# A change to a kernel

A Trainium2 kernel in raw Bass. Each change is traced through the code before it is run; then its result is given, and at the end why.

## The inputs

From the reference program:

~~~python
D_MODEL = 1024
BATCH = 1
SEQ = 1024
DEPTH = 2
DEC_BATCH = 8
DEC_SEQ = 1
PAST_LEN = 4096
PAGE_SIZE = 128
HEAD_DIM = 64
ROT_DIM = HEAD_DIM // 4
ROPE_THETA = 500000.0
DILATED_GROUPS = ((128, 1), (512, 4), (2048, 16))
N_GROUPS_A = len(DILATED_GROUPS)
N_HEADS_A = D_MODEL // HEAD_DIM
N_HEADS_B = D_MODEL // HEAD_DIM
N_KV_HEADS_B = 2
GQA_B = N_HEADS_B // N_KV_HEADS_B
WINDOW_B = 128
BLOCK_B = 128
D_FF = 2816
CONV_W = 3
N_MIXERS = 2
N_LAYERS_A = (DEPTH + 1) // 2
N_LAYERS_B = DEPTH // 2
ALPHA = (2.0 * DEPTH) ** 0.25
BETA = (8.0 * DEPTH) ** -0.25
LN_EPS = 1e-5
NEG_INF = -1e30
SCALE = 1.0 / math.sqrt(HEAD_DIM)
kernel_name = "hybrid_dilated_swa_sink_convffn_step"
~~~

The reference program's inputs, by name, type and shape:

~~~text
x_prompt: float32 [1, 1024, 1024]
x_sample: float32 [8, 1, 1024]
cache_a1: float32 [1, 8, 2, 128, 16, 64]
cache_a2: float32 [1, 8, 2, 512, 16, 64]
cache_a3: float32 [1, 8, 2, 2048, 16, 64]
cache_b: float32 [1, 8, 2, 128, 2, 64]
state_ffn: float32 [2, 8, 2, 2816]
w_qkv_a: float32 [1, 1024, 9216]
w_o_a: float32 [1, 1024, 1024]
w_qkv_b: float32 [1, 1024, 1280]
b_qkv_b: float32 [1, 1280]
sinks_b: float32 [1, 16]
w_o_b: float32 [1, 1024, 1024]
b_o_b: float32 [1, 1024]
w_up: float32 [2, 1024, 5632]
conv_w: float32 [2, 3, 2816]
conv_b: float32 [2, 2816]
w_down: float32 [2, 2816, 1024]
ln_g: float32 [2, 2, 1024]
ln_b: float32 [2, 2, 1024]
~~~

## The kernel

This version passes the check below. Parts that the changes do not touch are left out, as marked.

~~~python
import math
from contextlib import ExitStack
import numpy as np
import concourse.bass as bass
from concourse import mybir
F32 = mybir.dt.float32
F32R = mybir.dt.float32r
ALU = mybir.AluOpType
ACT = mybir.ActivationFunctionType
AX_X = mybir.AxisListType.X
P = 128
D = 1024
SEQ = 1024
NS = 8
T = SEQ + NS
PAST = 4096
HD = 64
# ... lines 18 to 21 left out
NG = len(GROUPS)
DIL = [d for _, d in GROUPS]
NKV_B = 2
# ... lines 25 to 30 left out
KT = D // P
PAIRS = NH // 2
QT = SEQ // P
# ... lines 34 to 36 left out
CW = 352
KEYS = 128
# ... lines 39 to 59 left out
def span(i, n):
    return slice(i, i + n) if isinstance(i, int) else bass.ds(i, n)
# ... lines 62 to 83 left out
SUPER = QT // 2
# ... lines 85 to 95 left out
def mixer_a(nc, x_hi, x_lo, dram, s_roll):
    ctx = ExitStack()
    sems = []
    with ctx:
# ... lines 100 to 115 left out
        rot = sb("rot", [P, CW])
        qp = sb("qp", [P, 2, CW])
# ... lines 118 to 129 left out
        qs, ks = (sb(name, [P, NG, PAIRS, NS]) for name in ("qs", "ks"))
# ... lines 131 to 150 left out
        s_shuf, s_t1, s_t2, s_qp, s_kqhi, s_kqlo = (sem(x) for x in ("shuf", "t1", "t2", "qp", "kqhi", "kqlo"))
        kq_out = [sem("kq_out0"), sem("kq_out1")]
# ... lines 153 to 157 left out
        s_rep, s_lst, s_lcp = (sem(x) for x in ("replicas", "last_stats", "last_copied"))
        s_dcon, s_dvs, s_ddiag, s_qz, s_gz, s_qbd, s_key, s_val = (
            sem("d_" + x) for x in ("con", "vs", "diag", "qz", "gz", "qbd", "key", "val"))
        s_dmin, s_dexp, s_dstep, s_dnorm, s_dtr, s_dpts, s_dn, s_dfin, s_dpn, s_dom, s_dot = (
            sem("d_" + x) for x in ("min", "exp", "step", "norm", "tr", "pts", "dn", "fin", "pn", "om", "ot"))
        ring = [raw[:, 0]] + [units_kv[:, k] for k in (0, 2, 4, 5, 6, 7, 1, 3, 8, 9, 10, 11)]
        RD = len(ring)
        d_in = [sem(f"d_unit{i}") for i in range(RD)]
        qbd = [x.rearrange("p (b m c) -> p b m c", b=NS, m=KT) for x in (
            cos[:, 0:NS * KT * 16], sin[:, 0:NS * KT * 16], raw[:, 1].rearrange("p a b -> p (a b)"))]
        flat = ev[:, :, :].rearrange("p a b -> p (a b)")
# ... lines 169 to 175 stand in the diff
        copies1 = [o[:, 0, 1 + w, 0:512].rearrange("p (b x i) -> p b x i", b=2, i=32) for w in range(2)]
        copies2 = [o[:, 0, 1 + w, 512:768].rearrange("p (x e) -> p x e", x=16) for w in range(2)]
        last_bank = x_bank, pt_bank[0]
        probs = vt[:, 0:2 * NG * (KEYS + 1)].rearrange("p (h c) -> p h c", h=2)
        dn = vt[:, 776:968].rearrange("p (h g m s) -> p h g m s", h=2, g=NG, m=PAIRS)
        turned_sp = sp[:, :, :, :, :].rearrange("p a b c d -> p (a b c d)")
        pts = turned_sp[:, 0:768].rearrange("p (h g r) -> p h g r", h=2, g=NG)
        pn = turned_sp[:, 768:960].rearrange("p (g m s) -> p g m s", g=NG, m=PAIRS)
        ot, ot2 = (turned_sp[:, a:a + 64].rearrange("p (m s) -> p m s", m=PAIRS) for a in (960, 1024))
        om = [cos[:, 0:D], sin[:, 0:D]]
        diag = raw[:, 1].rearrange("p a b -> p (a b)")
        key_bank, v_banks = gb, (s_bank, pt_bank)
        kc = KEYS + 1
        units = [("k", g, b) for g in range(NG) for b in range(NS)]
        units += [("v", g, b) for half in range(2) for g in range(NG) for b in range(4 * half, 4 * half + 4)]
        fours = len(units) // 8
        before, slot_of, loads = [], [], []
        for i in range(len(units)):
            before.append(None if i < 9 or 16 <= i < 20 else i - 9 if i < 16 else i - RD)
            slot_of.append(i if i < 9 else i - 7 if before[i] is None else slot_of[before[i]])
            loads.append(1 if before[i] is None else loads[before[i]] + 1)
        NI = PAIRS * NG
        NB = NI * 3
        NU = NI * SUPER
        def steps(body):
            for u in range(-SUPER, NU + 2):
                body(u, u // SUPER, u % SUPER)
        def attends(u):
            return 0 <= u < NU
        def projects(i):
            return i + 1 < NI
        def pair_group(i):
            return divmod(i, NG)
        def merged(i, s):
            q, g = pair_group(i)
            if not 0 <= i < NI or q == 0 or g == 0 or s < 2:
                return None
            return q, 4 * (g - 1) + 2 * (s - 2)
        def stats_due(i, s):
            q, g = pair_group(i)
            return q if 0 <= i < NI and q > 0 and g == 0 and s == 2 else None
        def first_key(u, j):
            i, s = divmod(u, SUPER)
# ... lines 219 to 237 left out
        def store_merged(queue, p, tiles=slice(0, QT)):
            cols = slice(tiles.start * P, tiles.stop * P)
            need(queue, s_fbr, 8 * p + tiles.stop)
            queue.dma_start(dram["o_scr"][p * P:(p + 1) * P, cols], o[:, p % 2, 0, cols]).then_inc(s_oout, 16)
# ... lines 242 to 244 left out
        def _(sp_e):
# ... lines 246 to 257 left out
            sp_e.dma_start(vt[0:HD, 0:QT * P], dram["sel"]).then_inc(s_const, 16)
# ... lines 259 to 263 left out
            def load_unit(i):
                kind, g, b = units[i]
                slot, prior = slot_of[i], before[i]
# ... lines 267 to 270 left out
                elif i < 7:
                    sp_e.wait_ge(s_scores, 4 * (NU - SUPER))
                elif i < 9:
                    sp_e.wait_ge(s_gemm, 3 * NB)
                elif prior is None:
                    sp_e.wait_ge(s_scores, 4 * NU)
# ... lines 277 to 280 left out
                if kind == "k":
                    sp_e.dma_start(ring[slot], dram["k_dec0"][g * NS + b]).then_inc(d_in[slot], 16)
                else:
                    src = dram[f"cache{g}"][b, 1].rearrange("(k s) f -> k s f", s=DIL[g])[:, 0, :]
                    sp_e.dma_start(ring[slot], src.rearrange("k (a f) -> k a f", a=KT)).then_inc(d_in[slot], 16)
            def store_turned(i1, r):
                q1, g1 = pair_group(i1)
                off, width = CHUNKS[r % 3]
                if r < 3:
                    need(sp_e, s_qp, 6 * i1 + r + 1)
                    sp_e.dma_start(dram["kT"][g1][q1 * P:(q1 + 1) * P, off:off + width], qp[:, r % 2, 0:width]
                                   ).then_inc(kq_out[r % 2], 16)
            def body(u, i, s):
                q, g = pair_group(i)
                if attends(u):
                    roll(u)
                    if s == 0:
                        need(sp_e, s_evac, 9 * (i + 1))
# ... lines 299 to 305 stand in the diff
                        store_turned(i + 1, r)
                if u == NU - SUPER - 1:
                    for k in range(1, 7):
                        load_unit(k)
                if stats_due(i, s):
                    send_stats(sp_e, stats_due(i, s))
                    fetch_stats(sp_e, stats_due(i, s), s_srin, 0, 1)
                if attends(u) and q >= 2 and g == 0 and s == 1:
                    store_merged(sp_e, q - 2)
            steps(body)
            for k in range(7, len(units) // 2 + RD):
# ... lines 317 to 327 left out
            sp_e.wait_ge(s_vout, 16 * NI)
            sp_e.wait_ge(kq_out[0], 32 * NI)
            sp_e.wait_ge(kq_out[1], 16 * NI)
        @block.scalar
        def _(act):
# ... lines 333 to 351 left out
            def exponentials(u):
                i, s = divmod(u, SUPER)
# ... lines 354 to 362 left out
            def evacuate_o(u):
                i, s = divmod(u, SUPER)
# ... lines 365 to 368 left out
                for h in range(2):
                    rows = slice(HD * h, HD * h + HD)
                    src = pv_bank[rows, :].rearrange("p (i x q) -> p i x q", i=2, x=2)[:, :, h, :]
                    last = act.copy(pair_tokens(o[rows, q % 2, g, 0:SEQ], g, s), pair_shape(src, g))
                last.then_inc(s_oev, 1)
            def high_probs(u):
                need(act, s_pv, 2 * u)
                for j in range(2):
                    c0 = 2 * first_key(u, j)
                    need(act, s_ptr, 2 * u + j + 1)
                    act.copy(pt_hi[:, j, c0:], pt_bank[j][:, c0:]).then_inc(s_pthi, 1)
# ... lines 380 to 383 left out
            def high_turned(i1, r):
# ... lines 385 to 389 left out
                if r % 3 == 2:
                    act.copy((ks, qs)[r // 3][:, g1, i1 // NG, :], qp[:, r % 2, n:width])
                act.copy(class_tiles(kq_hi[i1 % 2][:, r // 3, :], g1)[:, :, a:b],
                         class_major(qp[:, r % 2, 0:n], g1)).then_inc(s_kqhi, 1)
# ... lines 394 to 414 left out
            def body(u, i, s):
# ... lines 416 to 420 left out
                if u == NU + 1:
# ... lines 422 to 443 left out
            for half in range(2):
                act.wait_ge(s_dmin, half + 1)
                act.activation(probs[:, half, :], key_bank[half][:, 0:NG * kc], ACT.Exp, scale=-1.0,
# ... lines 447 to 450 left out
            for half in range(2):
                store_merged(act, PAIRS - 1, slice(4 * half, 4 * half + 4))
        @block.gpsimd
        def _(pool):
# ... lines 455 to 457 left out
            def turn(i1, r):
# ... lines 459 to 463 left out
                need(pool, kq_out[r % 2], (32, 16)[r % 2] * i1 + (0, 0, 16, 16, 32, 16)[r])
                pool.tensor_tensor(qp[:, r % 2, 0:width], ev[:, r % 2, 0:width], cos[:, off:off + width],
                                   ALU.mult).then_inc(s_t2, 1)
                need(pool, s_t1, k + 1)
                need(pool, s_t2, k + 1)
                pool.tensor_tensor(qp[:, r % 2, 0:width], rot[:, 0:width], qp[:, r % 2, 0:width],
# ... lines 470 to 475 left out
                pool.tensor_tensor(lo, class_major(qp[:, r % 2, 0:n], g1), f32(hi), ALU.subtract).then_inc(s_kqlo, 1)
            pool.memset(vt[HD:P, 0:QT * P], 0.0).then_inc(s_zero, 1)
# ... lines 478 to 487 left out
            steps(body)
            pool.wait_ge(s_wlo, NB)
            pool.memset(qbd[2], 0.0).then_inc(s_qz, 1)
            pool.wait_ge(s_t2, 6 * NI)
            pool.memset(qbd[0], 0.0).then_inc(s_qz, 1)
            pool.wait_ge(s_t1, 6 * NI)
            pool.memset(qbd[1], 0.0).then_inc(s_qz, 1)
            pool.wait_ge(s_kqhi, 6 * NI)
            pool.wait_ge(s_qz, NG)
            for g in range(NG):
                for h in range(2):
# ... lines 499 to 504 stand in the diff
                pool.dma_start(dst, dram[name]).then_inc(s_dcon, 16)
            pool.wait_ge(s_vout, 16 * NI)
            for g in range(NG):
                pool.dma_start(vs[:, g], dram["vT"][g].rearrange("(m p) s -> p m s", p=P)[:, :, SEQ:T]).then_inc(s_dvs, 16)
        @block.vector
        def _(dve):
            swap = [i ^ (ROT // 2) if i < ROT else i for i in range(32)]
            for i in range(KT):
                dve.wait_ge(s_xhi, i + 1)
                dve.tensor_tensor(x_lo[:, i, :], o[:, (i % 6) // NG, i % NG, :], f32(x_hi[:, i, :]),
                                  ALU.subtract).then_inc(s_xlo, 1)
# ... lines 516 to 538 left out
            def factors(q):
# ... lines 540 to 543 left out
                for g in range(NG):
                    last = dve.tensor_tensor(plain(dd[:, g, :], g), plain(mw[:, g, :], g), natural(den, g), ALU.mult)
# ... lines 546 to 549 left out
                for g in range(NG):
                    last = dve.tensor_tensor(fw[:, g, :], mw[:, g, :], mt[:, :], ALU.mult)
# ... lines 552 to 555 left out
            def replicate_stats(w):
                if w == 0:
                    dve.wait_ge(s_dcon, 64)
                    dve.wait_ge(s_fbr, 8 * (PAIRS - 1))
                    dve.wait_ge(s_masked, 4 * NU)
                else:
                    dve.wait_ge(s_probs, 4 * NU)
                cols = st[:, (PAIRS - 1) % 2, 48 * w:48 * w + 48]
                dve.tensor_tensor(copies1[w],
                                  cols[:, 16:32].rearrange("p (x b) -> p b x", b=2).unsqueeze(3).broadcast_to((P, 2, 8, 32)),
                                  only1.unsqueeze(1).unsqueeze(1).broadcast_to((P, 2, 8, 32)), ALU.mult)
                dve.tensor_tensor(copies2[w], cols[:, 32:48].unsqueeze(2).broadcast_to((P, 16, 16)),
                                  only2.unsqueeze(1).broadcast_to((P, 16, 16)), ALU.mult).then_inc(s_rep, 1)
            def merge_tile(q, j):
                p, k = q - 1, 8 * (q - 1) + j
                if j == 0:
                    need(dve, s_oev, NG * SUPER * q)
                need(dve, s_fb, k + 1)
                need(dve, s_fbr, k)
                dve.tensor_tensor(fbm[:, :, :], x_bank[:, 0:NG * P].rearrange("p (g t) -> p g t", g=NG),
                                  o[:, p % 2, :, j * P:(j + 1) * P], ALU.mult).then_inc(s_fbm, 1)
# ... lines 577 to 579 left out
            def mask_scores(u):
                i, s = divmod(u, SUPER)
# ... lines 582 to 593 left out
            def low_probs(u):
                for j in range(2):
                    c0 = 2 * first_key(u, j)
                    need(dve, s_pthi, 2 * u + j + 1)
                    dve.tensor_tensor(pt_lo[:, j, c0:], pt_bank[j][:, c0:], f32(pt_hi[:, j, c0:]),
# ... lines 599 to 604 left out
            def turn(i1, r):
# ... lines 606 to 609 left out
                dve.stream_shuffle(rot[:, 0:width], ev[:, r % 2, 0:width], mask=swap).then_inc(s_shuf, 1)
                need(dve, s_shuf, k + 1)
                dve.tensor_tensor(rot[:, 0:width], rot[:, 0:width], sin[:, off:off + width], ALU.mult).then_inc(s_t1, 1)
            def body(u, i, s):
                q, g = pair_group(i)
                i0, s0 = divmod(u - 1, SUPER)
# ... lines 616 to 619 left out
                if u == NU - SUPER:
# ... lines 621 to 643 left out
            def clear_keys():
                dve.wait_ge(s_evac, 9 * NI)
                for half in range(2):
                    dve.memset(key_bank[half][:, 0:NG * kc], 0.0).then_inc(s_gz, 1)
            def smallest(half):
                dve.wait_ge(s_dcon, 64)
# ... lines 650 to 652 left out
            def normalise(half):
# ... lines 654 to 656 left out
                dve.tensor_scalar(probs[:, half, :], probs[:, half, :], den[:, col], None, ALU.mult).then_inc(s_dnorm, 1)
# ... lines 658 to 672 left out
            def own_heads(half):
# ... lines 674 to 676 left out
                for x in range(2):
                    cols = slice(512 * x, 512 * x + 512)
# ... lines 679 to 699 left out
        def _(pe):
# ... lines 701 to 705 left out
            def spread_stats(w):
                pe.wait_ge(s_rep, w + 1)
                if w == 0:
                    pe.wait_ge(s_dcon, 64)
                    pe.wait_ge(s_fbm, 8 * (PAIRS - 1))
                else:
                    pe.wait_ge(s_ptlo, 2 * NU)
                to = last_bank[w]
                pe.transpose(to[0:16, 0:P], st[:, (PAIRS - 1) % 2, 48 * w:48 * w + 16], ident[:, :])
                for h in range(2):
                    for b in range(2):
                        pe.matmul(to[0:16, P:2 * P], rows1[:, h, b, :],
                                  copies1[w][:, b, 4 * h:4 * h + 4, :].rearrange("p c i -> p (c i)"),
                                  start=(h + b == 0), stop=(h + b == 2))
                for h in range(2):
                    last = pe.matmul(to[0:16, 2 * P:3 * P], rows2[:, h, :],
# ... lines 722 to 724 left out
            def spread_factors(q, j):
                if j == 0:
                    need(pe, s_f, q)
                if j in (0, 4):
                    need(pe, s_vlo, 2 * min(NG * q + 2 + j // 4, NI))
# ... lines 730 to 732 left out
            def scores(u):
                i, s = divmod(u, SUPER)
                if s == 0:
                    need(pe, s_kqlo, 6 * (i + 1))
# ... lines 737 to 739 left out
                for j in range(2):
                    t, w0 = 2 * s + j, first_key(u, j)
                    for h in range(2):
                        rows = slice(HD * h, HD * h + HD)
                        q_cols, k_cols = slice(t * P, (t + 1) * P), slice((t - 1) * P + w0, (t + 1) * P)
                        product(pe, s_bank[h][:, 2 * P * j + w0:2 * P * (j + 1)],
                                kq_hi[i % 2][rows, 1, q_cols], kq_lo[i % 2][rows, 1, q_cols],
                                kq_hi[i % 2][rows, 0, k_cols], kq_lo[i % 2][rows, 0, k_cols],
                                True, True).then_inc(s_scores, 1)
            def weigh_values(u):
                i, s = divmod(u, SUPER)
# ... lines 751 to 753 left out
                for j in range(2):
                    need(pe, s_ptlo, 2 * u + j + 1)
                    b0 = first_key(u, j) // P
                    for b in range(b0, 2):
                        kt = 2 * s + j - 1 + b
                        cols = slice(b * 2 * P, (b + 1) * 2 * P)
                        last = product(pe, pv_bank[:, 2 * P * j:2 * P * (j + 1)], v_hi[:, kt, :], v_lo[:, kt, :],
                                       pt_hi[:, j, cols], pt_lo[:, j, cols], b == b0, b == 1)
# ... lines 762 to 796 left out
            def body(u, i, s):
                if attends(u):
                    scores(u)
                if u == NU + 1:
# ... lines 801 to 803 left out
                if u == NU + 1:
# ... lines 805 to 816 left out
                elif u >= NU - SUPER:
                    key_four(u - (NU - SUPER))
                if merged(i, s):
                    spread_factors(merged(i, s)[0], merged(i, s)[1] + 1)
            def arrived(i):
                for j in range(4):
                    pe.wait_ge(d_in[slot_of[i + j]], 16 * loads[i + j])
            def key_four(n):
                i, (_, g, b0) = 4 * n, units[4 * n]
                half = b0 // 4
                if n == 0:
                    pe.wait_ge(s_qbd, 1)
# ... lines 829 to 842 stand in the diff
                for g in range(NG):
                    k = half * NG + g
                    need(pe, s_dpts, k - 1)
                    if k == 0:
                        pe.wait_ge(s_oev, NU)
                    pe.transpose((pv_bank, gb[0])[k % 2][:, 0:P], probs[:, half, g * kc:g * kc + KEYS], ident[:, :]
                                 ).then_inc(s_dtr, 1)
            def value_four(n):
                i, (_, g, b0) = 4 * n + len(units) // 2, units[4 * n + len(units) // 2]
                half = b0 // 4
                arrived(i)
                if n % NG == 0:
                    pe.wait_ge(s_dpts, NG * (half + 1))
                if n == 0:
                    pe.wait_ge(s_masked, 4 * NU)
                if n == NG:
                    pe.wait_ge(s_ptlo, 2 * NU)
                    pe.wait_ge(s_lcp, 2)
                for x in range(2):
                    for j in range(4):
                        rows = slice(32 * j, 32 * j + 32)
                        rhs = ring[slot_of[i + j]].rearrange("p a b -> p (a b)")[:, 512 * x:512 * x + 512]
                        last = pe.matmul(v_banks[half][x][rows, :], pts[:, half, g, rows], rhs, start=(g == 0),
                                         stop=(g == NG - 1), tile_position=(0, 32 * j))
                last.then_inc(s_val, 1)
            def spread_own():
                pe.wait_ge(s_dn, 1)
                for half in range(2):
                    for g in range(NG):
                        dst = gb[1][:, g * PAIRS * NS:(g + 1) * PAIRS * NS].rearrange("p (m s) -> p m s", s=NS)
                        last = pe.matmul(dst[:, :, 4 * half:4 * half + 4], sel_h, dn[:, half, g], start=True, stop=True)
                last.then_inc(s_dfin, 1)
            def gather_heads(half):
                pe.wait_ge(s_dom, half + 1)
                dst = pv_bank[:, 0:PAIRS * NS].rearrange("p (m s) -> p m s", s=NS)
# ... lines 878 to 907 left out
RING = 3
# ... lines 909 to 942 left out
        for what, k, at in NORM:
# ... lines 944 to 946 left out
    views, at = {}, 0
# ... lines 948 to 952 left out
def trunk(nc, x_hi, x_lo, banks, ring, zb, dram, layer):
# ... lines 954 to 958 left out
    with ctx:
# ... lines 960 to 989 left out
        s_ze, s_zx, s_z, s_add, s_rows = (sem(x) for x in ("ze", "zx", "z", "add", "rows"))
# ... lines 991 to 1095 left out
        def _(act):
            def split(b):
                cols = slice(0, pieces(b) * P)
                act.wait_ge(w_in[b % RING], 16 * (b // RING + 1))
                need(act, s_blk, b - RING + 1)
                act.copy(w_hi[:, b % RING, cols], raw[:, b % RING, cols]).then_inc(s_whi, 1)
# ... lines 1102 to 1193 left out
        def _(pool):
# ... lines 1195 to 1197 left out
            def split(b):
                cols = slice(0, pieces(b) * P)
                pool.wait_ge(s_whi, b + 1)
                pool.tensor_tensor(w_lo[:, b % RING, cols], raw[:, b % RING, cols],
                                   f32(w_hi[:, b % RING, cols]), ALU.subtract).then_inc(s_wlo[0], 1)
# ... lines 1203 to 1219 left out
            def norm(stage, what, k):
                n, zp, part = CHUNKS[stage % NCH][1], stage % 2, stage // NCH
                if what == "affine" and stored(stage) and stage == N_STAGES - 1:
                    m = 2 * k + 1
                    pool.wait_ge(s_norm, 4 * stage + k + 1)
                    pool.tensor_scalar(z[zp][:, m, 0:n], z[zp][:, m, 0:n], ln[:, part, 0, m:m + 1],
                                       ln[:, part, 1, m:m + 1], ALU.mult, ALU.add).then_inc(s_yodd, 1)
                if what == "affine" and not stored(stage):
                    for m in (2 * k, 2 * k + 1):
                        pool.wait_ge(s_xhi, KT * stage + m + 1)
                        pool.tensor_scalar(z[zp][:, m, 0:n], z[zp][:, m, 0:n], ln[:, part, 0, m:m + 1],
                                           ln[:, part, 1, m:m + 1], ALU.mult, ALU.add).then_inc(s_y, 1)
            split(0)
            for b in range(n_blocks):
# ... lines 1234 to 1251 left out
                if kind == "u":
# ... lines 1253 to 1257 left out
                    else:
                        pool.tensor_copy(gtail[:, m, :], gbuf[:, m % 2, n - NS:n + 2]).then_inc(s_save, 1)
# ... lines 1260 to 1270 left out
        def _(dve):
            def split(b):
                cols = slice(0, pieces(b) * P)
                dve.wait_ge(s_whi, b + 1)
                dve.tensor_tensor(w_lo[:, b % RING, cols], raw[:, b % RING, cols],
                                  f32(w_hi[:, b % RING, cols]), ALU.subtract).then_inc(s_wlo[1], 1)
# ... lines 1277 to 1280 left out
            def residual(kind, c, m):
# ... lines 1282 to 1294 left out
                dve.scalar_tensor_tensor(out=bank, in0=f32(x_hi[:, m, off:off + n]), scalar=ALPHA,
                                         in1=bank, op0=ALU.mult, op1=ALU.add).then_inc(s_zx, 1)
                dve.wait_ge(s_zx, zi + 1)
                dve.scalar_tensor_tensor(out=dst, in0=f32(x_lo[:, m, off:off + n]), scalar=ALPHA,
                                         in1=bank, op0=ALU.mult, op1=ALU.add).then_inc(s_z, 1)
# ... lines 1300 to 1304 left out
            def convolve(c, m):
# ... lines 1306 to 1319 left out
                dve.scalar_tensor_tensor(out=a, in0=gbuf[:, mp, 2:2 + k], scalar=tap(m, 2), in1=a,
                                         op0=ALU.mult, op1=ALU.add).then_inc(s_conv, 1)
            def gate(b, c, m):
# ... lines 1323 to 1325 left out
                dve.tensor_tensor(a[:, 0:n], a[:, 0:n], u_bank[m % 2][:, 0:n], ALU.mult).then_inc(s_mul, 1)
# ... lines 1327 to 1345 left out
            def scale(stage, k):
# ... lines 1347 to 1349 left out
                dve.tensor_tensor(zz, zz, rstd[:, 0:n].unsqueeze(1).broadcast_to((P, 2, n)),
                                  ALU.mult).then_inc(s_norm, 1)
# ... lines 1352 to 1369 left out
            def sample_rows():
                taps_of = lambda i: taps[:, :, i].unsqueeze(2).broadcast_to((P, FT, NS))
                old, new = state[:, :, 0, :], state[:, :, 1, :]
                dve.tensor_tensor(old, old, taps_of(0), ALU.mult).then_inc(s_rows, 1)
                dve.wait_ge(s_rows, 1)
                dve.tensor_tensor(old, old, taps_of(3), ALU.add)
                dve.tensor_tensor(new, new, taps_of(1), ALU.mult).then_inc(s_rows, 1)
# ... lines 1377 to 1408 left out
        def _(pe):
# ... lines 1410 to 1439 left out
            def multiply(b):
# ... lines 1441 to 1445 left out
                for kt in range(nk):
                    if b == 0 and kt % 2 == 0:
                        pe.wait_ge(s_olo, kt // 2 + 1)
                    cols = slice(kt * P, (kt + 1) * P)
# ... lines 1450 to 1452 left out
            def project_ahead(b):
                i, wp = slots[b][2], b % RING
                pe.wait_ge(s_wlo[b % 2], b // 2 + 1)
                for c in range(2):
# ... lines 1457 to 1459 left out
                    for kt in range(KT):
                        cols = slice(kt * P, (kt + 1) * P)
# ... lines 1462 to 1489 left out
def mixer_b(nc, x_hi, x_lo, banks, ring, zb, dram):
    ctx = ExitStack()
    sems = []
    with ctx:
# ... lines 1494 to 1509 left out
        rot = sb("rot", [P, CW])
        t2 = sb("t2", [P, CW])
        qp = sb("qp", [P, 2, CW])
# ... lines 1513 to 1522 left out
        qbd = sb("d_qbd", [P, NS, NKV_B, 16])
# ... lines 1524 to 1542 left out
        kc = KEYS + 1
# ... lines 1544 to 1550 left out
        s_shuf, s_t1, s_t2, s_qp, s_rhi, s_rlo = (sem(x) for x in ("shuf", "t1", "t2", "qp", "rhi", "rlo"))
# ... lines 1552 to 1567 left out
        TURNS = [(K0, 0), (Q0, 0), (K0, 1), (Q0, 1), (K0, 2), (Q0, 2)] + [(b, ch) for b in range(K1, NBLK) for ch in range(3)]
# ... lines 1569 to 1604 left out
        def _(sp_e):
# ... lines 1606 to 1608 left out
            def store(r):
                off, width, n = tokens(r)
                need(sp_e, s_qp, r + 1)
                rows = slice(HD, 2 * HD) if TURNS[r][0] == K1 else slice(0, HD)
                sp_e.dma_start(dram["kT_b"][rows, off:off + width], qp[0:HD, r % 2, 0:width]).then_inc(r_out[r % 2], 16)
# ... lines 1614 to 1621 left out
            for dst, src in ((vb, dram["cache_b"][:, 1].rearrange("b k f -> k b f")), (diag[:, :], dram["diag1"]),
                             (sel_h[:, :], dram["sel_h"]), (own[:, :, :], dram["own"]), (own_x[:, :, :, :], dram["own_x"]),
                             (sink[:, :], dram["sink_rows"])):
                sp_e.dma_start(dst, src).then_inc(s_dcon, 16)
# ... lines 1626 to 1628 left out
            for kv in range(NKV_B):
                for x in range(2):
                    sp_e.dma_start(vs[HD * x:HD * x + HD, kv, :], dram["vT_b"][HD * kv:HD * kv + HD, SEQ:T]).then_inc(s_dvs, 16)
# ... lines 1632 to 1655 left out
        def _(act):
# ... lines 1657 to 1675 left out
            def high(r):
# ... lines 1677 to 1680 left out
                elif n < width:
                    m = pair_of(r)
                    act.wait_ge(s_dz, 2)
                    for h in range(2):
                        rows = slice(HD * h, HD * h + HD)
                        act.copy(qbd[rows, :, 2 * m // GQA_B, 2 * m + h], qp[rows, r % 2, n:width])
                act.copy(place(r, k_hi, q_hi), qp[:, r % 2, 0:n]).then_inc(s_rhi, 1)
            def high_probs(s):
                for i in range(2):
                    c0 = 2 * first_key(s, i)
                    need(act, s_ptr, 2 * s + i + 1)
                    need(act, s_pv, 2 * s - 2)
                    act.copy(pt_hi[s % 2][:, i, c0:], pt_bank[i][:, c0:]).then_inc(s_pthi, 1)
            def evacuate_o(s):
# ... lines 1695 to 1698 left out
                for h in range(2):
                    rows = slice(64 * h, 64 * h + 64)
# ... lines 1701 to 1760 left out
        def _(pool):
# ... lines 1762 to 1765 left out
            def rotate(r):
                off, width, n = tokens(r)
                need(pool, s_evac, r + 1)
                pool.tensor_tensor(t2[:, 0:width], ev[:, r % 2, 0:width], cos[:, off:off + width],
                                   ALU.mult).then_inc(s_t2, 1)
# ... lines 1771 to 1774 left out
                pool.tensor_tensor(qp[:, r % 2, 0:width], rot[:, 0:width], t2[:, 0:width], ALU.add).then_inc(s_qp, 1)
            def cosine(r):
# ... lines 1777 to 1781 left out
                pool.tensor_tensor(qp[:, r % 2, 0:width], ev[:, r % 2, 0:width], cos[:, off:off + width],
                                   ALU.mult).then_inc(s_t2, 1)
# ... lines 1784 to 1790 left out
            pool.memset(qbd[:, :, :, :], 0.0).then_inc(s_dz, 1)
# ... lines 1792 to 1814 left out
        def _(dve):
# ... lines 1816 to 1819 left out
            def rotate(r):
# ... lines 1821 to 1823 left out
                dve.stream_shuffle(rot[:, 0:width], ev[:, r % 2, 0:width], mask=swap).then_inc(s_shuf, 1)
                need(dve, s_shuf, r + 1)
                dve.tensor_tensor(rot[:, 0:width], rot[:, 0:width], sin[:, off:off + width], ALU.mult).then_inc(s_t1, 1)
            def rotate_early(r):
# ... lines 1828 to 1831 left out
                dve.tensor_tensor(qp[:, r % 2, 0:width], rot[:, 0:width], qp[:, r % 2, 0:width], ALU.add).then_inc(s_qp, 1)
# ... lines 1833 to 1848 left out
            def invert(s):
# ... lines 1850 to 1855 left out
                for i in range(2):
                    w0 = first_key(s, i)
                    for h in range(2):
                        dve.tensor_scalar(sp[:, s % 3, i, h, w0:], sp[:, s % 3, i, h, w0:],
                                          rden[:, s % 3, i, h:h + 1], None, ALU.mult).then_inc(s_normed, 1)
            def low_probs(s):
                for i in range(2):
                    c0 = 2 * first_key(s, i)
# ... lines 1864 to 1867 left out
            dve.tensor_scalar(bias[:, 3:], bias[:, 3:], -SCALE, None, ALU.mult).then_inc(s_prep, 1)
# ... lines 1869 to 1879 left out
            def smallest():
                dve.wait_ge(s_dcon, 16 * 6)
# ... lines 1882 to 1944 left out
        def _(pe):
            def chunk(c):
# ... lines 1947 to 1954 left out
                for kt in range(KT):
                    cols = slice(kt * P, (kt + 1) * P)
# ... lines 1957 to 1959 left out
            def part(n, j):
                for k in range(PART * j, PART * (j + 1)):
# ... lines 1962 to 1967 left out
                    cols = slice(kt * P, (kt + 1) * P)
# ... lines 1969 to 1973 left out
            def scores(s):
# ... lines 1975 to 1980 left out
                for i in range(2):
                    t, w0 = 2 * j + i, first_key(s, i)
                    for h in range(2):
                        rows = slice(64 * h, 64 * h + 64)
                        qc, kc = slice(t * P, (t + 1) * P), slice((t - 1) * P + w0, (t + 1) * P)
                        product(pe, s_bank[h][:, 2 * P * i + w0:2 * P * (i + 1)],
                                q_hi[rows, n % 2, qc], q_lo[rows, n % 2, qc],
                                k_hi[rows, kv, kc], k_lo[rows, kv, kc], True, True).then_inc(s_scores, 1)
# ... lines 1989 to 1998 left out
            def weigh_values(s):
# ... lines 2000 to 2005 left out
                for i in range(2):
                    need(pe, s_ptlo, 2 * s + i + 1)
                    b0 = first_key(s, i) // P
                    for b in range(b0, 2):
                        kt = 2 * j + i - 1 + b
                        cols = slice(b * 2 * P, (b + 1) * 2 * P)
# ... lines 2012 to 2016 left out
            def key_products():
# ... lines 2018 to 2020 left out
                for half in range(2):
                    for own_key in range(2):
                        for kv in range(NKV_B):
                            for j in range(4):
                                b, c0 = 4 * half + j, half * kc + KEYS * own_key
                                rhs = kown[:, kv, b:b + 1] if own_key else kd[:, kv, b, :]
                                last = pe.matmul(gemm_bank[32 * j:32 * j + 16, c0:c0 + (1 if own_key else KEYS)],
                                                 qbd[:, b, kv, :], rhs, start=(kv == 0), stop=(kv == NKV_B - 1),
                                                 tile_position=(0, 32 * j))
                last.then_inc(s_dkey, 1)
            def turn_sample_probs():
                pe.wait_ge(s_dnorm, 1)
                for half in range(2):
                    last = pe.transpose(gemm_bank[:, half * P:(half + 1) * P], probs[:, half, 0:KEYS], ident[:, :])
                last.then_inc(s_dtr, 1)
            def value_products():
                pe.wait_ge(s_dpts, 1)
                pe.wait_ge(s_dn, 1)
                for half in range(2):
                    for j in range(4):
                        rows = slice(32 * j, 32 * j + 32)
                        pe.matmul(gemm_bank[rows, 2 * P + half * P:3 * P + half * P], pts[:, half, rows], vb[:, 4 * half + j, :],
                                  start=True, stop=True, tile_position=(0, 32 * j))
                dst = gemm_bank[:, 0:PAIRS * NS].rearrange("p (m s) -> p m s", s=NS)
# ... lines 2045 to 2047 left out
            def gather_heads():
                pe.wait_ge(s_dom, 1)
                dst = gemm_bank[:, PAIRS * NS:2 * PAIRS * NS].rearrange("p (m s) -> p m s", s=NS)
                for half in range(2):
                    for x in range(2):
                        rows = slice(HD * x, HD * x + HD)
                        last = pe.matmul(dst[rows, :, 4 * half:4 * half + 4], om2[:, half, :], own_x[:, x], start=True, stop=True)
# ... lines 2055 to 2081 left out
def roll_pieces(dram, it):
    pieces = []
    for g, rows in ((2, 8), (1, 1), (0, 1), (3, 1)):
        src, dst = (dram["cache_b"], dram["roll_b"]) if g == 3 else (dram[f"cache{g}"], dram[f"roll{g}"])
        keep = dst.shape[2]
        cut = 1016 if keep == KEYS - 1 else keep
        d = dst.rearrange("b k r d -> (b k) (r d)").rearrange("n (a c) -> n a c", c=cut)
        s = src[:, :, 1:, :].rearrange("b k r d -> (b k) (r d)").rearrange("n (a c) -> n a c", c=cut)
        n = d.shape[1] // rows
        for j in range(4):
            for p in range(rows):
# ... lines 2093 to 2099 left out
def build(nc, dram):
# ... lines 2101 to 2105 left out
    ring = [nc.alloc_sbuf_tensor(name, [P, RING, KT * P], dt) for name, dt in (("raw", F32), ("w_hi", F32R), ("w_lo", F32R))]
    zb = nc.alloc_sbuf_tensor("zb", [P, KT, CW], F32)
    for layer in range(2):
        if layer:
            mixer_b(nc, x_hi, x_lo, banks, ring, zb, dram)
        names = {"w_o": f"w_o{layer}", "w_up": f"w_up{layer}", "w_down": f"w_down{layer}"}
        trunk(nc, x_hi, x_lo, banks, ring, zb, {**dram, **{k: dram[v] for k, v in names.items()}}, layer)
# ... lines 2113 to 2116 left out
def shape_constants():
    f = np.float32
    pos = np.concatenate([np.arange(SEQ), np.full(NS, PAST)]).astype(f)
    inv = (f(THETA) ** (-np.arange(ROT // 2, dtype=f) * f(2.0) / f(ROT))).astype(f)
    ang = (pos[:, None] * inv[None, :]).astype(f)
    c, s = np.cos(ang).astype(f).T, np.sin(ang).astype(f).T
    cos, sin = np.ones((P, T), f), np.zeros((P, T), f)
    half = ROT // 2
    for h in (0, HD):
        cos[h:h + half], cos[h + half:h + ROT] = c, c
        sin[h:h + half], sin[h + half:h + ROT] = -s, s
    i, q = np.arange(P)[:, None], np.arange(P)[None, :]
    big = f(BIG)
    cur = np.where(q <= i, f(0), big)
    out = dict(
        cos=cos, sin=sin, ident=np.eye(P, dtype=f),
        mask_a=np.concatenate([np.where(q >= i, f(0), big), cur], 1).astype(f),
        mask_b=np.concatenate([np.where(q > i, f(0), big), cur], 1).astype(f),
        mask_c=np.where((q <= i) & (q // HD == i // HD), f(0), big).astype(f))
    sel = np.zeros((HD, QT, P), f)
    for r in range(2 * QT):
        for part in (0, 32):
            sel[part + r, r % QT, HD * (r // QT):HD * (r // QT) + HD] = 1
    out["sel"] = sel.reshape(HD, QT * P)
    row = np.arange(P)
    h, b4, real = row % 32, row // 32, row % 32 < NH
    out["diag0"] = ((np.arange(D)[None] // HD == h[:, None]) & real[:, None]).astype(f)
    out["diag1"] = ((np.arange(P)[None] // HD == (h // GQA_B)[:, None]) & real[:, None]).astype(f)
    out["sel_b"] = ((b4[:, None] == np.arange(4)) & real[:, None]).astype(f)
    out["sel_h"] = ((h[:, None] % 2 == np.arange(P)[None] // HD) & real[:, None]).astype(f)
    pairs, seqs = np.arange(PAIRS)[None, :, None], np.arange(4)[None, None, :]
    own = lambda want: ((b4[:, None, None] == seqs) & want & real[:, None, None]).astype(f)
    out["own"] = own((h // 2)[:, None, None] == pairs)
    out["own_x"] = np.stack([own(h[:, None, None] == 2 * pairs + x) for x in range(2)], 1)
# ... lines 2151 to 2157 stand in the diff
    return w.reshape(k // P, P, n // P, P).transpose(2, 1, 0, 3).reshape(n // P, P, k)
def feature_tiles(v):
    return np.moveaxis(v.reshape(v.shape[:-1] + (-1, P)), (-1, -2), (0, 1))
def lay_out(x_prompt, x_sample, cache_a1, cache_a2, cache_a3, cache_b, state_ffn, w_qkv_a, w_o_a, w_qkv_b,
            b_qkv_b, sinks_b, w_o_b, b_o_b, w_up, conv_w, conv_b, w_down, ln_g, ln_b):
    ins = shape_constants()
    ins["xT"] = np.concatenate([x_prompt[0], x_sample[:, 0]], 0).T
    w = w_qkv_a[0].reshape(KT, P, NG, 3, PAIRS, P)[:, :, :, [1, 0, 2]]
    ins["w_a"] = w.transpose(4, 2, 3, 1, 0, 5).reshape(PAIRS * NG * 3, P, D)
    for g, cache in enumerate((cache_a1, cache_a2, cache_a3)):
        ins[f"cache{g}"] = cache[0].reshape(NS, 2, cache.shape[3], D)
    ins["cache_b"] = cache_b[0].reshape(NS, 2, KEYS, NKV_B * HD)
    ins["k_dec0"] = np.concatenate([
        ins[f"cache{g}"][:, 0, ::DIL[g]].reshape(NS, KEYS, KT, P).transpose(0, 3, 2, 1) for g in range(NG)])
    ins["k_dec1"] = ins["cache_b"][:, 0].transpose(0, 2, 1)[:, :, None, :]
    wq, wk, wv = np.split(w_qkv_b[0], (NH * HD, NH * HD + P), axis=1)
    bq, bk, bv = np.split(b_qkv_b[0], (NH * HD, NH * HD + P))
    twice = lambda a, kv: np.concatenate([a[..., HD * kv:HD * kv + HD]] * 2, -1)
    ins["w_b"] = weight_blocks(np.concatenate([twice(wk, 0), twice(wk, 1), wv, wq], 1))
    ins["bias_b"] = feature_tiles(np.concatenate([twice(bk, 0), twice(bk, 1), bv, bq]))
# ... lines 2178 to 2187 left out
    ins["taps"] = np.stack([feature_tiles(np.concatenate([conv_w[i], conv_b[i][None]])) for i in range(2)])
# ... lines 2189 to 2192 left out
OUTPUTS = {
    "yT": (D, T), "kT": (NG, D, T), "vT": (NG, D, T), "kT_b": (P, T), "vT_b": (P, T), "gT": (2, P, FT, 2 + NS),
    "roll0": (NS, 2, 127, D), "roll1": (NS, 2, 511, D), "roll2": (NS, 2, 2047, D), "roll_b": (NS, 2, KEYS - 1, P),
    "roll_ffn": (2, NS, DFF)}
SCRATCH = {"st_scr": (96, P), "o_scr": (D, T)}
def kernel(**inputs):
# ... lines 2199 to 2208 left out
    for g, (win, dil) in enumerate(GROUPS):
# ... lines 2210 to 2212 left out
        outs.append(prompt.reshape(1, 1, 2, keep, NH, HD))
        new = np.stack([r["kT"][g][:, SEQ:].T, r["vT"][g][:, SEQ:].T], 1)[:, :, None]
        outs.append(np.concatenate([r[f"roll{g}"], new], 2).reshape(1, NS, 2, -1, NH, HD))
    prompt = np.stack([r["kT_b"][:, SEQ - KEYS:SEQ].T, r["vT_b"][:, SEQ - KEYS:SEQ].T])
    outs.append(prompt.reshape(1, 1, 2, KEYS, NKV_B, HD))
    new = np.stack([r["kT_b"][:, SEQ:].T, r["vT_b"][:, SEQ:].T], 1)[:, :, None]
    outs.append(np.concatenate([r["roll_b"], new], 2).reshape(1, NS, 2, KEYS, NKV_B, HD))
    g_rows = r["gT"].transpose(0, 3, 2, 1).reshape(2, 2 + NS, DFF)
    outs.append(g_rows[:, None, :2])
    outs.append(np.stack([r["roll_ffn"], g_rows[:, 2:]], 2))
    return tuple(np.ascontiguousarray(x) for x in outs)
~~~

## The check

Each version is built for the chip and then run in the instruction-level simulator with its race detector on. The run must end, and the outputs must be finite and agree with the reference within bounds. A version can fail by a data race, a semaphore race, a deadlock, NaN or inf, wrong values, a read of memory that it has not written, or a refusal by the build. The simulator fills memory that was never written with NaN and refuses most reads of bytes that still belong to an earlier tile.

## Change 1, to the kernel above

~~~diff
--- before.py
+++ after.py
@@ -169,7 +169,8 @@
         vs = flat[:, 0:192].rearrange("p (g m s) -> p g m s", g=NG, m=PAIRS)
         sel_h, sel_b, nmx, den = rot[:, 0:128], rot[:, 128:132], rot[:, 132:134], rot[:, 134:136]
         own = rot[:, 136:168].rearrange("p (m s) -> p m s", m=PAIRS)
-        spread = rot[:, 168:312]
+        spread, one = rot[:, 168:313], rot[:, 312:313]
+        own_qk = qp[:, :, :].rearrange("p a b -> p (a b)")[:, 0:NG * NS * 16].rearrange("p (g b c) -> p g b c", g=NG, b=NS)
         only1, only2 = spread[:, 0:32], spread[:, 32:48]
         rows1 = spread[:, 48:112].rearrange("p (h b r) -> p h b r", h=2, b=2)
         rows2 = spread[:, 112:144].rearrange("p (h r) -> p h r", h=2)
@@ -299,7 +300,7 @@
                         sp_e.dma_start(dram["vT"][g][q * P:(q + 1) * P, :], vt[:, :]).then_inc(s_vout, 16)
                 if s in SPLIT_AT and i + 2 < NI:
                     load_block(3 * (i + 1) + SPLIT_AT[s] + 2)
-                if u == NU - SUPER - 1:
+                if u == NU - SUPER - 3:
                     load_unit(0)
                 if projects(i):
                     for r in TURNED_AT[s]:
@@ -499,6 +500,18 @@
                     rows = slice(HD * h, HD * h + HD)
                     dst = qbd[g][rows].rearrange("r b m c -> r b (m c)")[:, :, h:h + 18 * (PAIRS - 1) + 1:18]
                     last = pool.tensor_copy(dst, qs[rows, g].rearrange("r m s -> r s m"))
+            last.then_inc(s_qbd, 1)
+            pool.wait_ge(s_qbd, 1)
+            pool.wait_ge(kq_out[0], 32 * NI)
+            pool.wait_ge(kq_out[1], 16 * NI)
+            pool.wait_ge(s_kqlo, 6 * NI)
+            pool.memset(own_qk, 0.0).then_inc(s_qz, 1)
+            pool.wait_ge(s_qz, NG + 1)
+            for g in range(NG):
+                for h in range(2):
+                    rows = slice(HD * h, HD * h + HD)
+                    last = pool.tensor_tensor(own_qk[rows, g, :, h:16:2], qs[rows, g].rearrange("r m s -> r s m"),
+                                              ks[rows, g].rearrange("r m s -> r s m"), ALU.mult)
             last.then_inc(s_qbd, 1)
             pool.wait_ge(s_qp, 6 * NI)
             for dst, name in ((sel_h, "sel_h"), (sel_b, "sel_b"), (own, "own"), (spread, "spread")):
@@ -829,14 +842,18 @@
                 if n < 2:
                     pe.wait_ge(s_gz, n + 1)
                 arrived(i)
-                cols = [(m, own_key) for own_key in range(2) for m in range(KT)]
-                for m, own_key in cols:
+                c0 = g * kc
+                for m in range(KT):
                     for j in range(4):
-                        c0 = g * kc + KEYS * own_key
-                        rhs = ks[:, g, m, b0 + j:b0 + j + 1] if own_key else ring[slot_of[i + j]][:, m, :]
-                        last = pe.matmul(key_bank[half][32 * j:32 * j + 16, c0:c0 + (1 if own_key else KEYS)],
-                                         qbd[g][:, b0 + j, m, :], rhs, start=(m == 0), stop=(m == KT - 1),
-                                         tile_position=(0, 32 * j))
+                        pe.matmul(key_bank[half][32 * j:32 * j + 16, c0:c0 + KEYS], qbd[g][:, b0 + j, m, :],
+                                  ring[slot_of[i + j]][:, m, :], start=(m == 0), stop=(m == KT - 1),
+                                  tile_position=(0, 32 * j))
+                if n == 0:
+                    pe.wait_ge(s_qbd, 2)
+                    pe.wait_ge(s_dcon, 64)
+                for j in range(4):
+                    last = pe.matmul(key_bank[half][32 * j:32 * j + 16, c0 + KEYS:c0 + KEYS + 1], own_qk[:, g, b0 + j, :],
+                                     one, start=True, stop=True, tile_position=(0, 32 * j))
                 last.then_inc(s_key, 1)
             def turn_probs(half):
                 pe.wait_ge(s_dnorm, half + 1)
@@ -2151,7 +2168,7 @@
     r, t = np.arange(2 * QT), np.arange(P)[:, None]
     rows1 = [r[None] == 8 * h + 4 * b + t // 32 for h in range(2) for b in range(2)]
     rows2 = [r[None] == 8 * h + t % HD // 8 for h in range(2)]
-    out["spread"] = np.concatenate([t % 32 == np.arange(32), 8 * (t // HD) + t % 8 == np.arange(16)] + rows1 + rows2, 1).astype(f)
+    out["spread"] = np.concatenate([t % 32 == np.arange(32), 8 * (t // HD) + t % 8 == np.arange(16)] + rows1 + rows2 + [t >= 0], 1).astype(f)
     return {k: np.ascontiguousarray(v) for k, v in out.items()}
 def weight_blocks(w):
     k, n = w.shape
~~~

### Trace

**Step 1. The hunks.**
- H1: `spread` grows to `rot[:, 168:313]`. New names are `one = rot[:, 312:313]` and `own_qk`, the first 384 flat columns of `qp`, viewed [P, 3, 8, 16].
- H2: `load_unit(0)` on SP moves two steps earlier. It touches `ring[0] = raw[:, 0]` and `d_in[0]`.
- H3: Pool adds waits on `s_qbd`, `kq_out`, `s_kqlo` and `s_qz`, a memset of `own_qk`, six products `qs*ks`, and a second `s_qbd` increment.
- H4: in `key_four` the own-key chain of 8 × 4 matmuls becomes 4 single matmuls `own_qk` × `one`, with waits `s_qbd >= 2` and `s_dcon >= 64`.
- H5: the constant `spread` gains a column of ones.

**Step 2. Shapes of H1 and H5.** The constant had 32 + 16 + 4·16 + 2·16 = 144 columns, matching 168:312. `t >= 0` has shape (128, 1), so it is now 145, matching 168:313. `rot` has CW = 352 columns. `one` is spread column 144, beyond `rows2` at 112:144. `qp` is 2·352 = 704 flat columns, and 384 fit: slot 0 whole, plus columns 0:32 of slot 1. `one` is written by the `spread` DMA, one of four adding 16 to `s_dcon`, so `s_dcon >= 64` covers it. The lines that declare DRAM inputs are left out.

**Step 3. Constants for H2.** NI = 24, NB = 72, SUPER = 4, NU = 96. The old position was u = 91 (i = 22, s = 3). The new one is u = 89 (i = 22, s = 1). Unit 0 has `before = None`, slot 0, so it writes `raw[:, 0]`.

**Step 4. Is `raw[:, 0]` free at u = 89?** Pool waits `s_wlo >= NB` before clearing `qbd[2]` in `raw[:, 1]`, so `raw` stages the weight blocks. SP loads blocks under `i + 2 < NI`, so the last loads come at i = 21, blocks 68 + `SPLIT_AT[s]`. The diff indexes `SPLIT_AT[s]` as an offset, and its values are left out. At i = 22 no block is loaded, so the move crosses no `load_block` on SP. The printed branches of `load_unit` begin at `elif i < 7`, so unit 0 is handled by an earlier branch in lines 267 to 270, which are left out. Any wait there moves with the call. The printed lines show no writer or reader of `raw[:, 0]` that the move passes.

**Step 5. Can SP block at u = 89 in a cycle?** After the call SP issues `store_turned(23, r)` for s = 1 to 3, and Pool's `turn` needs `kq_out` from those stores. A cycle exists only if unit 0's wait depends on a turn of iteration 23 issued at s ≥ 1. The sibling waits (`s_scores >= 4·92`, `s_gemm >= 3·NB`) belong to units 3 to 8, which stay where they were. Blocks loaded at i = 21 are split within one iteration, independent of the K stores of iteration 23 as far as the print goes. The deciding wait is unprinted, so this place stays open without a shown fault.

**Step 6. Who still uses `qp` when Pool clears `own_qk`?**
- SP's stores read `qp[:, r % 2]` for r = 0, 1, 2: two on `kq_out[0]` and one on `kq_out[1]` per iteration. The totals are 32·24 = 768 and 16·24 = 384, the same as SP's final waits. Pool waits for these full counts.
- ACT's `high_turned` reads `qp`, with 6 per iteration. `pool.wait_ge(s_kqhi, 6 * NI)` stands earlier on Pool. The copy into `ks`/`qs` comes before the copy that carries the increment. The PSUM page of the Trainium skill calls the ScalarE queue strict FIFO, and the existing `qs` copies already rest on this wait.
- Pool's own `lo` subtraction reads `qp`, and is covered by the new `s_kqlo >= 144`. That subtraction reads `hi`, made from the finished `qp`, so the last write of `qp` lies behind it too.

No reader is left uncovered.

**Step 7. Can those waits be met?** All stores for i1 = 23 are issued at i = 22, u ≤ 91. They come before `load_unit(1..6)` at u = 91. They need only `s_qp`, which Pool raised inside `steps(body)`. Nothing they depend on lies behind Pool's tail, so no cycle forms.

**Step 8. Semaphore counts on Pool.** `s_qz` has three increments, a wait at 3, then a fourth and a wait at 4; the order is forced. For `s_qbd`, Pool waits for 1 itself before issuing the second increment, so the value 1 always comes from the copies and 2 from the products. PE waits 1 and then 2. Each wait has one possible source.

**Step 9. The products.** `own_qk[rows, g, :, h:16:2]` is [64, 8, 8]. `qs[rows, g]` rearranged is [64, s = 8, m = 8], the same shape. All three operands are fp32 SBUF on the same partitions, legal for GpSimd. The six writes are disjoint, since g differs or the rows and column parity differ. They follow the memset through `s_qz >= 4`. Only the last product (g = 2, rows 64:128) carries the increment. The GPSIMD page says the queue does not order cores against each other, but completion needs all eight cores, each working through its share in turn, so the earlier products are done when it fires.

**Step 10. Values.** In `qbd` the stride 18 puts `qs[r, m]` at (m, c = 2m + h). The old result for head 2m + h was the sum over rows 64h:64h+64 of q·k for pair m. Now `own_qk[r, g, b, 2m + h] = qs[r, g, m, b]·ks[r, g, m, b]` on those rows and zero on the others. The matmul with lhsT [128, 16] and `one` [128, 1] sums over partitions, giving the same dot product at output row 32j + 2m + h. For n = 0: g = 0, b0 = 0, column 128. For n = 3: units[12] has g = 1, b0 = 4, column 129 + 128 = 257. For n = 5: g = 2, column 386, inside 387.

**Step 11. PSUM bits.** The `start=True` matmul clears the written-bits of quadrant j over the bank, but not the data. It is issued after all m = 0 to 7 of that quadrant's key group, so no open group is cut. The next group in that bank opens with `start=(m == 0)`. The four matmuls write different column tiles. `s_key` is still raised once per call on the last matmul, and the PSUM page states that matmuls complete in program order.

**Step 12. Does the new PE wait at n = 0 (u = 92) close a cycle?** `s_dcon` needs Pool's four DMAs, issued after `s_qp >= 144` and after the H3 block. Pool's earlier waits concern projections and turns of iteration 23, which were done at i = 22 and which `scores(92)` already needs through `s_kqlo >= 144`. The `s_vout` wait on Pool comes after those DMAs. PE is therefore released without work from later steps.

**Step 13. Later users of `qp` and `rot[:, 312]`.** `steps` projects nothing after i = 22, and none of the other printed decode views lies in `qp`. The DMA into column 312 follows `s_qp >= 144`, and the add that raises `s_qp` is the last printed reader of `rot`. `own_qk` stays intact until n = 5.

**Step 14. Forecast.** No printed line yields a fault. The riskiest new access is the memset of `own_qk` over `qp`, closed by `pool.wait_ge(kq_out[0], 32 * NI)`, `kq_out[1]`, `s_kqhi` and `s_kqlo`. The remaining doubt is the earlier `load_unit(0)`, whose wait is unprinted; a race on `raw[:, 0]` or an SP stall would come from there. The version is expected to pass.

Verdict before the run: it passes the check (chance of passing: 77 in 100).

### Result

The version passed the check. It also gave the right result on a Trainium2 chip.

## Why change 1 passed

A near version failed with a data race:

~~~text
RaceCondition: Serialization hazard (Pool instruction with Q7 core 0 writing SBUF partitions 64-79 then Pool instruction with Q7 core 4 writing SBUF partitions 64-79): the earlier instruction is Pool instruction #519 and engine Pool is only synchronized with Pool instructions through #513 when the current instruction issues; two Q7 cores both reading, or both writing, the same 16 SBUF partitions at the same time can corrupt data and hang the Pool engine (seen on trn2 hardware). Make the Pool engine wait for the earlier instruction's completion before it issues the current one.
Earlier instruction:
[cut]
~~~

From that version to this one:

~~~diff
--- before.py
+++ after.py
@@ -502,4 +502,5 @@
                     last = pool.tensor_copy(dst, qs[rows, g].rearrange("r m s -> r s m"))
             last.then_inc(s_qbd, 1)
+            pool.wait_ge(s_qbd, 1)
             pool.wait_ge(kq_out[0], 32 * NI)
             pool.wait_ge(kq_out[1], 16 * NI)
~~~

The tightest place was on Pool, between the existing `qbd` copies and the new `pool.memset(own_qk, 0.0)`. The last copy (g = 2, h = 1) writes `rows = slice(HD * h, HD * h + HD)`, partitions 64 to 127. Q7 cores count from the operand's start partition, so core 0 writes partitions 64-79. The memset starts at partition 0, so core 4 writes 64-79. This matches the message's pair. The printed text does not name the two instructions, but the diff fixes them: the one added wait is on the semaphore that the last copy raises, and the memset is the only Pool compute instruction between that wait and `pool.wait_ge(s_qz, NG + 1)`.

The deciding rule comes from the message: two Q7 cores both writing, or both reading, the same 16 partitions at once can corrupt data and hang Pool on trn2. The check is on partitions, so it applies although `qbd` and `own_qk` are different tensors. The Trainium skill's "GPSIMD Engine Reference" states that consecutive Pool instructions are no barrier between cores.

`pool.wait_ge(s_qbd, 1)` makes Pool wait for that copy's completion before the memset issues. In the near version the waits left between them (`kq_out`, `s_kqlo`) count DMAs and earlier Pool work, not the copies; the message shows Pool synchronized only through #513 while the earlier instruction is #519. Before the change no printed Pool compute followed the copies, only DMA issues. After the memset, `pool.wait_ge(s_qz, NG + 1)` does the same for the products.

The trace in hindsight. The trace missed the real risk, though: step 8 quoted the wait on `s_qbd` only as a guard against an ambiguous semaphore count, and no step tested the memset against its Pool neighbour, the last copy on partitions 64 to 127. Step 14 named the memset as riskiest, but for readers of `qp`, and did not list `pool.wait_ge(s_qbd, 1)`. Steps 6, 10 and 12 carried the rest. Steps 4 and 5 rested on unit 0's left-out wait, step 13 on left-out lines. The run settles both doubts about the earlier `load_unit(0)`: no race reported on `raw[:, 0]` and no stall.

To carry over. When a Pool compute instruction is added right after another whose operand starts at a different partition, work out which Q7 core writes each shared 16 partitions in both, and likewise which core reads them in both. If the cores differ, check for a wait on the earlier instruction's completion semaphore, even where the two write different tensors.
